# A change to a kernel

A Trainium2 kernel in Tile for eight cores. Each change is traced through the code before it is run; then its result is given, and at the end why.

## The inputs

From the reference program:

~~~python
D_MODEL = 1024
BATCH = 1
SEQ = 1024
DEPTH = 1
MIX_WIDTH = D_MODEL
POOL_WIDTH = MIX_WIDTH // 2
POOL_WINDOWS = (2, 4, 8, 16)
N_POOL_GROUPS = len(POOL_WINDOWS)
POOL_GROUP_WIDTH = POOL_WIDTH // N_POOL_GROUPS
ATTN_WIDTH = MIX_WIDTH - POOL_WIDTH
HEAD_DIM = 64
N_HEADS = ATTN_WIDTH // HEAD_DIM
IN_WIDTH = POOL_WIDTH + 3 * ATTN_WIDTH + N_HEADS
D_FF = 4 * D_MODEL
BLOCK_Q = 128
LN_EPS = 1e-5
NEG_INF = -1e30
ALPHA = float((2.0 * DEPTH) ** 0.25)
BETA = float((8.0 * DEPTH) ** -0.25)
kernel_name = "hybrid_pool_fox_postnorm_trunk"
_drawn_inputs = setup_float32
def setup_float32(seed: int = 0) -> dict:
    key = jax.random.key(0)
    ks = jax.random.split(key, 12)
    f32 = jnp.float32
    x = jax.random.normal(ks[0], (BATCH, SEQ, D_MODEL), f32)
    w_in = jax.random.normal(ks[1], (DEPTH, D_MODEL, IN_WIDTH), f32) * D_MODEL ** -0.5
    col_scale = np.ones((IN_WIDTH,), np.float32)
    col_scale[:POOL_WIDTH] = BETA
    col_scale[POOL_WIDTH + 2 * ATTN_WIDTH:POOL_WIDTH + 3 * ATTN_WIDTH] = BETA
    w_in = w_in * jnp.asarray(col_scale)
    b_f = 3.0 + 0.5 * jax.random.normal(ks[2], (DEPTH, N_HEADS), f32)
    pool_w = jax.random.normal(ks[3], (DEPTH, N_POOL_GROUPS, POOL_GROUP_WIDTH, POOL_GROUP_WIDTH), f32) * POOL_GROUP_WIDTH ** -0.5
    pool_scale = 1.0 + 0.1 * jax.random.normal(ks[4], (DEPTH, POOL_WIDTH), f32)
    w_out = jax.random.normal(ks[5], (DEPTH, MIX_WIDTH, D_MODEL), f32) * (MIX_WIDTH ** -0.5 * BETA)
    ln1_g = 1.0 + 0.05 * jax.random.normal(ks[6], (DEPTH, D_MODEL), f32)
    ln1_b = 0.02 * jax.random.normal(ks[7], (DEPTH, D_MODEL), f32)
    w_mlp1 = jax.random.normal(ks[8], (DEPTH, D_MODEL, D_FF), f32) * D_MODEL ** -0.5
    w_mlp2 = jax.random.normal(ks[9], (DEPTH, D_FF, D_MODEL), f32) * (D_FF ** -0.5 * BETA)
    ln2_g = 1.0 + 0.05 * jax.random.normal(ks[10], (DEPTH, D_MODEL), f32)
    ln2_b = 0.02 * jax.random.normal(ks[11], (DEPTH, D_MODEL), f32)
    return {"x": x, "w_in": w_in, "b_f": b_f, "pool_w": pool_w, "pool_scale": pool_scale,
            "w_out": w_out, "ln1_g": ln1_g, "ln1_b": ln1_b, "w_mlp1": w_mlp1,
            "w_mlp2": w_mlp2, "ln2_g": ln2_g, "ln2_b": ln2_b}
def setup_float32(seed=0):
    import zlib
    import numpy as np
    out = dict(_drawn_inputs(seed))
    spreads = {}
    factors = {'b_f': 32.216, 'pool_scale': 3.062, 'ln1_b': 2.752, 'ln2_b': 2.835}
    for name, (base, spread) in spreads.items():
        noise = np.random.default_rng([zlib.crc32(name.encode()), seed]).standard_normal(out[name].shape)
        drawn = base * np.exp(spread * noise) if base else spread * noise
        out[name] = __import__('jax').numpy.asarray(drawn.astype(out[name].dtype))
    for name, factor in factors.items():
        out[name] = (out[name] * factor).astype(out[name].dtype)
    return out
def setup_inputs():
    return {k: jnp.asarray(v).astype(jnp.bfloat16) for k, v in setup_float32(0).items()}
~~~

## The kernel

This version passes the check below.

~~~python
import concourse.bass as bass
import concourse.tile as tile
from concourse import mybir
ACT = mybir.ActivationFunctionType
ALU = mybir.AluOpType
AX = mybir.AxisListType
BF = mybir.dt.bfloat16
F32 = mybir.dt.float32
I32 = mybir.dt.int32
GROUP = [list(range(8))]
ALPHA = float(2.0 ** 0.25)
EPS = 1e-5
NEG = -1e30
ALL = ("core_a", "core_b", "hbm")
NC = 4
def input_shard_spec():
    return {
        "b_f": (None, ALL),
        "pool_w": (None, ("core_a", "core_b"), None, "hbm"),
        "pool_scale": (None, ALL),
        "w_out": (None, None, ALL),
        "ln1_g": (None, ALL),
        "ln1_b": (None, ALL),
        "w_mlp1": (None, None, ALL),
        "w_mlp2": (None, ALL, None),
    }
def kernel(tc, ins, outs):
    nc = tc.nc
    ds = bass.ds
    x = ins["x"][0]
    w_in, w_out = ins["w_in"][0], ins["w_out"][0]
    b_f, pool_w, pool_scale = ins["b_f"][0], ins["pool_w"][0], ins["pool_scale"][0]
    g1, b1, g2, b2 = (ins[k][0] for k in ("ln1_g", "ln1_b", "ln2_g", "ln2_b"))
    w1, w2 = ins["w_mlp1"][0], ins["w_mlp2"][0]
    out = outs[0][0]
    from contextlib import ExitStack
    es = ExitStack()
    sb = es.enter_context(tc.tile_pool(name="sb", bufs=1))
    pp = es.enter_context(tc.tile_pool(name="pp", bufs=2, space=bass.MemoryType.PSUM))
    nc.scalar.preload_act_table_set("natural_log_exp_and_others")
    ident = sb.tile([128, 128], BF, name="ident")
    nc.gpsimd.memset(ident[:], 1.0)
    nc.gpsimd.affine_select(out=ident[:], in_=ident[:], compare_op=ALU.is_equal, fill=0.0, base=0, pattern=[[-1, 128]], channel_multiplier=1)
    xs = [sb.tile([128, 1024], BF, name=f"xs{i}") for i in range(8)]
    wqk = sb.tile([128, 8, 128], BF, name="wqk")
    wvf = sb.tile([128, 8, 65], BF, name="wvf")
    wu = sb.tile([128, 8, 128], BF, name="wu")
    pw = sb.tile([128, 64], BF, name="pw")
    bf_t = sb.tile([128, 1], BF, name="bf_t")
    cols = sb.tile([128, 3], BF, name="cols")
    wo = sb.tile([128, 8, 128], BF, name="wo")
    w1s = sb.tile([128, 8, 512], BF, name="w1s")
    w2s = sb.tile([128, 4, 1024], BF, name="w2s")
    gb2 = sb.tile([4, 2, 256], BF, name="gb2")
    win_v = w_in.rearrange("(c p) n -> p c n", p=128)
    wz = sb.tile([128, 512], BF, name="wz")
    nc.vector.memset(wz[:], 0.0)
    def ldx(i):
        nc.sync.dma_start(xs[i][:], x[128 * i:128 * i + 128, :])
    ldx(0)
    nc.sync.dma_start(bf_t[:], b_f.unsqueeze(0).to_broadcast([128, 1]))
    ldx(1)
    pid = nc.sync.partition_id()
    nc.sync.dma_start(wvf[:, :, 0:64], win_v[:, :, ds(pid * 64 + 1536, 64)])
    nc.sync.dma_start(wvf[:, :, 64:65], win_v[:, :, ds(pid + 2048, 1)])
    ldx(2)
    ldx(3)
    nc.sync.dma_start(wqk[:, :, 0:64], win_v[:, :, ds(pid * 64 + 512, 64)])
    nc.sync.dma_start(wqk[:, :, 64:128], win_v[:, :, ds(pid * 64 + 1024, 64)])
    ldx(4)
    ldx(5)
    nc.sync.dma_start(wu[:], win_v[:, :, ds((pid // 2) * 128, 128)])
    nc.sync.dma_start(pw[:], pool_w[0])
    ldx(6)
    ldx(7)
    nc.sync.dma_start(cols[0:64, 0:1], pool_scale.unsqueeze(1))
    nc.sync.dma_start(cols[:, 1:2], g1.unsqueeze(1))
    nc.sync.dma_start(cols[:, 2:3], b1.unsqueeze(1))
    nc.sync.dma_start(wo[0:64], w_out[0:512, :].rearrange("(h p) n -> p h n", p=64))
    nc.sync.dma_start(wo[64:128], w_out[512:1024, :].rearrange("(h p) n -> p h n", p=64))
    nc.sync.dma_start(w1s[:], w1.rearrange("(c p) n -> p c n", p=128))
    nc.sync.dma_start(w2s[:], w2.rearrange("(c p) n -> p c n", p=128))
    nc.sync.dma_start(gb2[:, 0, :], g2.rearrange("(b c) -> b c", b=4))
    nc.sync.dma_start(gb2[:, 1, :], b2.rearrange("(b c) -> b c", b=4))
    def psT(dt=BF):
        return pp.tile([128, 1024 if dt == BF else 512], dt, name="T")
    qT = sb.tile([128, 1024], BF, name="qT")
    kT = sb.tile([128, 1024], BF, name="kT")
    R = sb.tile([128, 8, 2, 64], BF, name="R")
    U = sb.tile([128, 8, 64], BF, name="U")
    tri = sb.tile([128, 128], F32, name="tri")
    onesf = sb.tile([128, 128], F32, name="onesf")
    mask12 = sb.tile([12, 4], BF, name="mask12")
    mneg = sb.tile([128, 128], BF, name="mneg")
    mnegT = sb.tile([128, 128], BF, name="mnegT")
    D0 = sb.tile([128, 128], BF, name="D0")
    D0f = sb.tile([128, 128], BF, name="D0f")
    D1 = sb.tile([128, 128], BF, name="D1")
    colf = sb.tile([128, 3], F32, name="colf")
    ssel = sb.tile([128, 2, 2], BF, name="ssel")
    csel = sb.tile([32, 2, 128], BF, name="csel")
    grpo = sb.tile([128, 128], F32, name="grpo")
    sel4 = sb.tile([4, 32, 4], BF, name="sel4")
    eps_t = sb.tile([128, 1], F32, name="eps_t")
    vpid = nc.vector.partition_id()
    def const_a():
        nc.gpsimd.memset(tri[:], 1.0)
        nc.gpsimd.affine_select(out=tri[:], in_=tri[:], compare_op=ALU.is_ge, fill=0.0, base=0, pattern=[[1, 128]], channel_multiplier=-1)
        nc.gpsimd.memset(mneg[:], 0.0)
        nc.gpsimd.affine_select(out=mneg[:], in_=mneg[:], compare_op=ALU.is_ge, fill=NEG, base=0, pattern=[[-1, 128]], channel_multiplier=1)
        nc.gpsimd.memset(mnegT[:], 0.0)
        nc.gpsimd.affine_select(out=mnegT[:], in_=mnegT[:], compare_op=ALU.is_ge, fill=NEG, base=0, pattern=[[1, 128]], channel_multiplier=-1)
        nc.gpsimd.memset(R[:, :, 0, :], 1.0)
        nc.gpsimd.memset(onesf[:], 1.0)
        nc.gpsimd.memset(qT[64:96, :], 1.0)
        nc.gpsimd.memset(kT[64:96, :], 0.0)
        nc.gpsimd.memset(kT[96:97, :], 1.0)
        nc.vector.tensor_tensor(mask12[:], ident[0:12, 0:4], ident[0:12, 4:8], ALU.add)
        nc.vector.tensor_tensor(mask12[:], mask12[:], ident[0:12, 8:12], ALU.add)
    def const_b():
        dif_i = sb.tile([128, 128], I32, name="dif_i")
        nc.gpsimd.iota(dif_i[:], pattern=[[1, 128]], base=0, channel_multiplier=-1)
        cnt_i = sb.tile([128, 128], I32, name="cnt_i")
        nc.gpsimd.iota(cnt_i[:], pattern=[[1, 128]], base=1, channel_multiplier=0)
        wtab = sb.tile([128, 4, 3], F32, name="wtab")
        for g in range(4):
            wn = 2 << g
            nc.gpsimd.memset(wtab[:, g, 0:1], float(wn))
            nc.gpsimd.memset(wtab[:, g, 1:2], 1.0 / wn)
            nc.gpsimd.memset(wtab[:, g, 2:3], float(wn - 128))
        wsel = sb.tile([128, 3], F32, name="wsel")
        nc.vector.tensor_copy(wsel[:].unsqueeze(1), wtab[:, ds(vpid // 2, 1), :])
        dif = sb.tile([128, 128], F32, name="dif")
        nc.vector.tensor_copy(dif[:], dif_i[:])
        cnt = sb.tile([128, 128], F32, name="cnt")
        nc.vector.tensor_copy(cnt[:], cnt_i[:])
        nc.vector.tensor_scalar(cnt[:], cnt[:], wsel[:, 0:1], None, ALU.min)
        nc.vector.reciprocal(cnt[:], cnt[:])
        dt_ = sb.tile([128, 128], F32, name="dt_")
        dt2 = sb.tile([128, 128], F32, name="dt2")
        nc.vector.tensor_scalar(dt_[:], dif[:], wsel[:, 0:1], None, ALU.is_lt)
        nc.vector.scalar_tensor_tensor(dt_[:], dif[:], 0.0, dt_[:], ALU.is_ge, ALU.mult)
        nc.vector.scalar_tensor_tensor(D0[:], dt_[:], wsel[:, 1:2], ident[:], ALU.mult, ALU.subtract)
        nc.vector.tensor_tensor(dt2[:], dt_[:], cnt[:], ALU.mult)
        nc.vector.tensor_tensor(D0f[:], dt2[:], ident[:], ALU.subtract)
        nc.vector.tensor_scalar(D1[:], dif[:], wsel[:, 2:3], wsel[:, 1:2], ALU.is_lt, ALU.mult)
        nc.vector.tensor_copy(colf[0:64, 0:1], cols[0:64, 0:1])
    def const_c():
        nc.vector.tensor_copy(colf[:, 1:3], cols[:, 1:3])
        nc.gpsimd.memset(ssel[:], 0.0)
        nc.gpsimd.memset(ssel[:, 0, 0:1], 1.0)
        nc.gpsimd.memset(ssel[:, 1, 1:2], 1.0)
        nc.gpsimd.memset(csel[:], 1.0 / 1024)
        for p in range(2):
            par = ident[0:32, 0:32].rearrange("q (r p a) -> q p r a", p=2, a=2)[:, p]
            red = sb.tile([32, 1], F32, name=f"par{p}")
            nc.vector.tensor_reduce(red[:], par, AX.XY, ALU.add)
            nc.vector.tensor_scalar(csel[:, p, :], csel[:, p, :], red[:], None, ALU.mult)
        nc.gpsimd.memset(eps_t[:], EPS)
    def const_d():
        nc.gpsimd.memset(grpo[:], 0.25)
        gv = grpo[:].rearrange("p (x b) -> p x b", b=4)
        nc.gpsimd.affine_select(out=gv, in_=gv, compare_op=ALU.is_ge, fill=0.0, base=0, pattern=[[-4, 32], [0, 4]], channel_multiplier=1)
        nc.gpsimd.affine_select(out=gv, in_=gv, compare_op=ALU.is_ge, fill=0.0, base=3, pattern=[[4, 32], [0, 4]], channel_multiplier=-1)
        nc.vector.tensor_copy(sel4[:], ident[0:4, 0:4].unsqueeze(1).to_broadcast([4, 32, 4]))
    xT = sb.tile([128, 8, 1024], BF, name="xT")
    fcol = sb.tile([128, 8], F32, name="fcol")
    inc = sb.tile([128, 8], F32, name="inc")
    def tr(s):
        pT = psT()
        for c in range(8):
            nc.tensor.transpose(pT[:, 128 * c:128 * c + 128], xs[s][:, 128 * c:128 * c + 128], ident[:])
        src = pT[:].rearrange("p (c r) -> p c r", c=8)
        dst = xT[:, :, 128 * s:128 * s + 128]
        nc.vector.tensor_copy(dst[:, 0:4], src[:, 0:4])
        nc.scalar.copy(dst[:, 4:8], src[:, 4:8])
    def vf(s):
        pr = pp.tile([128, 65], F32, name="O")
        for c in range(8):
            nc.tensor.matmul(pr[:], lhsT=xT[:, c, 128 * s:128 * s + 128], rhs=wvf[:, c, :], start=(c == 0), stop=(c == 7))
        nc.vector.tensor_copy(R[:, s, 1, :], pr[:, 0:64])
        nc.vector.tensor_scalar(fcol[:, s:s + 1], pr[:, 64:65], bf_t[:], None, ALU.add)
    def qk_half(n):
        pq = pp.tile([128, 512], F32, name="M")
        cs = slice(512 * n, 512 * n + 512)
        for c in range(8):
            nc.tensor.matmul(pq[:], lhsT=wqk[:, c, :], rhs=xT[:, c, cs], start=(c == 0), stop=(c == 7))
        nc.scalar.mul(qT[0:64, cs], pq[0:64, :], 0.125)
        nc.vector.tensor_copy(kT[0:64, cs], pq[64:128, :])
    gst = {}
    def gate_a(n):
        hs = slice(4 * n, 4 * n + 4)
        f = fcol[:, hs]
        a = sb.tile([128, 4], F32, name=f"a{n}")
        nc.vector.scalar_tensor_tensor(a[:], f, -1.0, f, ALU.mult, ALU.max)
        e = sb.tile([128, 4], F32, name=f"e{n}")
        nc.scalar.activation(e[:], a[:], ACT.Exp, scale=-1.0)
        nc.scalar.activation(e[:], e[:], ACT.Ln, bias=1.0)
        ls = sb.tile([128, 4], F32, name=f"ls{n}")
        nc.vector.scalar_tensor_tensor(ls[:], f, 0.0, e[:], ALU.min, ALU.subtract)
        init = inc[:, 3:4] if n else 0.0
        nc.vector.tensor_tensor_scan(inc[:, hs], ls[:], ls[:], init, ALU.add, ALU.bypass)
        pref = sb.tile([128, 4], F32, name=f"pref{n}")
        nc.vector.tensor_tensor(pref[:], inc[:, hs], ls[:], ALU.subtract)
        gst[n] = (ls, pref)
    def gate_b(n):
        ls, pref = gst[n]
        pcf = pp.tile([128, 4], F32, name="O")
        nc.tensor.matmul(pcf[:], lhsT=tri[:], rhs=ls[:], start=True, stop=False)
        nc.tensor.matmul(pcf[:], lhsT=onesf[:], rhs=pref[:], start=False, stop=True)
        ncf = sb.tile([128, 4], F32, name=f"ncf{n}")
        nc.vector.tensor_scalar(ncf[:], pcf[:], -1.0, None, ALU.mult)
        c3 = sb.tile([128, 12], BF, name=f"c3{n}")
        r3 = sb.tile([128, 4], F32, name=f"r3{n}")
        nc.vector.tensor_copy(c3[:, 0:4], ncf[:])
        nc.vector.tensor_tensor(r3[:], ncf[:], c3[:, 0:4], ALU.subtract)
        nc.vector.tensor_copy(c3[:, 4:8], r3[:])
        nc.vector.tensor_tensor(c3[:, 8:12], r3[:], c3[:, 4:8], ALU.subtract)
        gst[n] = c3
    def gate_c(n):
        c3 = gst[n]
        pc3 = pp.tile([12, 128], BF, name="O")
        nc.tensor.transpose(pc3[:], c3[:], ident[:])
        nc.vector.tensor_tensor(
            kT[64:76, 512 * n:512 * n + 512].rearrange("p (b j) -> p b j", b=4),
            pc3[:].unsqueeze(1).to_broadcast([12, 4, 128]),
            mask12[:].unsqueeze(2).to_broadcast([12, 4, 128]),
            ALU.mult,
        )
    wuT = sb.tile([128, 1024], BF, name="wuT")
    wcu = sb.tile([128, 8, 64], BF, name="wcu")
    def pool_w_t():
        pT = psT()
        for c in range(8):
            nc.tensor.transpose(pT[:, 128 * c:128 * c + 128], wu[:, c, :], ident[:])
        nc.vector.tensor_copy(wuT[:], pT[:])
    def pool_w_m():
        pc = pp.tile([128, 8, 64], F32, name="M")
        for c in range(8):
            nc.tensor.matmul(pc[:, c, :], lhsT=wuT[:, 128 * c:128 * c + 128], rhs=pw[:], start=(c == 0), stop=(c == 7), skip_group_check=True)
        nc.scalar.copy(wcu[:], pc[:])
    def pool_proj(half):
        pu = pp.tile([128, 4, 64], F32, name="O")
        for i in range(4):
            s = 4 * half + i
            for c in range(8):
                nc.tensor.matmul(pu[:, i, :], lhsT=xT[:, c, 128 * s:128 * s + 128], rhs=wcu[:, c, :], start=(i == 0 and c == 0), stop=(i == 3 and c == 7), skip_group_check=True)
        nc.scalar.copy(U[:, 4 * half:4 * half + 4, :], pu[:])
    NSEM = 5 * NC
    mixT = [sb.tile([128, 256], BF, name=f"mixT{c}") for c in range(NC)]
    mixG = [sb.tile([128, 8, 256], BF, name=f"mixG{c}") for c in range(NC)]
    stS = [sb.tile([2, 2, 256], BF, name=f"stS{c}") for c in range(NC)]
    stG = [sb.tile([32, 256], BF, name=f"stG{c}") for c in range(NC)]
    x1S = [sb.tile([128, 256], BF, name=f"x1S{c}") for c in range(NC)]
    x1G = [sb.tile([128, 8, 256], BF, name=f"x1G{c}") for c in range(NC)]
    part = [[sb.tile([128, 1024], BF, name=f"part{c}_{j}") for j in range(2)] for c in range(NC)]
    zr = [sb.tile([128, 8, 256], BF, name=f"zr{c}") for c in range(NC)]
    oS = [sb.tile([128, 256], BF, name=f"oS{c}") for c in range(NC)]
    oG = [sb.tile([128, 8, 256], BF, name=f"oG{c}") for c in range(NC)]
    shared = mixG + stG + x1G + zr + oG
    xTs = sb.tile([128, 1024], BF, name="xTs")
    gbB = sb.tile([128, 2, 256], F32, name="gbB")
    with tc.collective(replica_groups=GROUP, shared_outs=[t[:] for t in shared], sems=NSEM) as cc:
        sems = [cc.sems[5 * c:5 * c + 5] for c in range(NC)]
        nmx, pts = {}, {}
        def s_blk(b):
            qs = slice(128 * b, 128 * b + 128)
            nk = 128 * (b + 1)
            nms = []
            for n0 in range(0, nk, 512):
                n1 = min(n0 + 512, nk)
                last = n1 == nk
                pS = pp.tile([128, 512], F32, name="S")
                nc.tensor.matmul(pS[:, 0:n1 - n0], lhsT=qT[0:76, qs], rhs=kT[0:76, n0:n1], start=True, stop=not last)
                if last:
                    nc.tensor.matmul(pS[:, nk - 128 - n0:nk - n0], lhsT=ident[:], rhs=mneg[:], start=False, stop=True)
                nm = sb.tile([128, 1], F32 if nk > 512 else BF, name=f"nm{b}_{n0}")
                nc.vector.tensor_reduce(nm[:], pS[:, 0:n1 - n0], AX.X, ALU.max, negate=True)
                nms.append(nm)
            if len(nms) == 2:
                nm = sb.tile([128, 1], BF, name=f"nmc{b}")
                nc.vector.tensor_tensor(nm[:], nms[0][:], nms[1][:], ALU.min)
            nmx[b] = nm
        def nm_row(c):
            q0 = 256 * c
            pm = pp.tile([1, 256], F32, name="O")
            for j in range(2):
                nc.tensor.matmul(pm[:, 128 * j:128 * j + 128], lhsT=nmx[2 * c + j][:], rhs=ident[:], start=(j == 0), stop=(j == 1), skip_group_check=True)
            nc.vector.tensor_copy(qT[96:97, q0:q0 + 256], pm[:])
        def st(c, k2):
            q0 = 256 * c
            nkb = 2 * c + 2
            if k2 == 0:
                pts[c] = sb.tile([128, 8, 256], BF, name="PT", bufs=2)
            PT = pts[c]
            pST = pp.tile([128, 2, 256], F32, name="S")
            for kb in (k2, k2 + 1):
                sl = slice(128 * kb, 128 * kb + 128)
                lastk = kb == nkb - 1
                qq = slice(q0 + 128, q0 + 256) if lastk else slice(q0, q0 + 256)
                dst = pST[:, 1, 0:128] if lastk else pST[:, kb - k2, :]
                nc.tensor.matmul(dst, lhsT=kT[0:97, sl], rhs=qT[0:97, qq], start=(kb == k2), stop=(kb == k2 + 1 and k2 + 2 < nkb), skip_group_check=True)
            if k2 + 2 == nkb:
                nc.tensor.matmul(pST[:, 0, 0:128], lhsT=ident[:], rhs=mnegT[:], start=False, stop=False, skip_group_check=True)
                nc.tensor.matmul(pST[:, 1, 0:128], lhsT=ident[:], rhs=mnegT[:], start=False, stop=True, skip_group_check=True)
                w = 384
            else:
                w = 512
            nc.scalar.activation(PT[:, k2:k2 + 2, :].rearrange("p a b -> p (a b)")[:, 0:w], pST[:].rearrange("p a b -> p (a b)")[:, 0:w], ACT.Exp)
        def pv(c):
            PT = pts[c]
            nkb = 2 * c + 2
            pO = pp.tile([128, 256], F32, name="O")
            for kb in range(nkb):
                lhsT = R[:, kb, :, :].rearrange("p a b -> p (a b)")
                if kb < nkb - 1:
                    nc.tensor.matmul(pO[:], lhsT=lhsT, rhs=PT[:, kb, :], start=(kb == 0), stop=False, skip_group_check=True)
                else:
                    nc.tensor.matmul(pO[:, 128:256], lhsT=lhsT, rhs=PT[:, kb, 0:128], start=False, stop=True, skip_group_check=True)
            rec = sb.tile([128, 256], F32, name="rec", bufs=2)
            nc.scalar.activation(rec[64:128, :], pO[0:64, :], ACT.Ln)
            nc.scalar.activation(rec[64:128, :], rec[64:128, :], ACT.Exp, scale=-1.0)
            nc.vector.tensor_tensor(mixT[c][64:128, :], pO[64:128, :], rec[64:128, :], ALU.mult)
        def pool_mix(c):
            pY = pp.tile([64, 256], F32, name="O")
            for j in range(2):
                b = 2 * c + j
                o_ = pY[:, 128 * j:128 * j + 128]
                nc.tensor.matmul(o_, lhsT=U[:, b, :], rhs=(D0f if b == 0 else D0)[:], start=(j == 0), stop=False, skip_group_check=True)
                if b:
                    nc.tensor.matmul(o_, lhsT=U[:, b - 1, :], rhs=D1[:], start=False, stop=(j == 1), skip_group_check=True)
            nc.vector.tensor_scalar(mixT[c][0:64, :], pY[:], colf[0:64, 0:1], None, ALU.mult)
        def send_mix(c):
            i = cc.remote_dma_broadcast_einops(mixG[c][:], mixT[c][:], remote_sem=sems[c][0], repeat="R p f -> S p R f")
            cc.wait_inc(sems[c][0], i, acquire=[mixG[c][:]])
        ys = {}
        def w_stage(c):
            pW = pp.tile([128, 256], F32, name="M")
            for h in range(8):
                nc.tensor.matmul(pW[:], lhsT=wo[:, h, :], rhs=mixG[c][:, h, :], start=(h == 0), stop=(h == 7))
            y = sb.tile([128, 256], F32, name="y", bufs=2)
            nc.vector.scalar_tensor_tensor(y[:], xTs[:, 256 * c:256 * c + 256], ALPHA, pW[:], ALU.mult, ALU.add)
            yb = sb.tile([128, 256], BF, name="yb", bufs=2)
            nc.vector.tensor_copy(yb[:], y[:])
            yq = sb.tile([128, 256], BF, name="yq", bufs=2)
            nc.scalar.activation(yq[:], y[:], ACT.Square)
            ys[c] = (y, yb, yq)
        def w_stat(c):
            y, yb, yq = ys[c]
            ps = pp.tile([2, 256], F32, name="M")
            nc.tensor.matmul(ps[:], lhsT=ssel[:, 0, :], rhs=yb[:], start=True, stop=False)
            nc.tensor.matmul(ps[:], lhsT=ssel[:, 1, :], rhs=yq[:], start=False, stop=True)
            nc.vector.tensor_copy(stS[c][:, 0, :], ps[:])
            nc.vector.tensor_tensor(stS[c][:, 1, :], ps[:], stS[c][:, 0, :], ALU.subtract)
            i = cc.remote_dma_broadcast_einops(stG[c][:], stS[c][:], remote_sem=sems[c][1], repeat="R p a f -> S (R p a) f")
            cc.wait_inc(sems[c][1], i, acquire=[stG[c][:]])
        def ln1_stage(c):
            y = ys[c][0]
            pm = pp.tile([128, 2, 256], F32, name="M")
            for k in range(2):
                nc.tensor.matmul(pm[:, k, :], lhsT=csel[:, k, :], rhs=stG[c][:], start=(k == 0), stop=(k == 1), skip_group_check=True)
            mu2 = sb.tile([128, 256], F32, name="mu2", bufs=2)
            nc.scalar.activation(mu2[:], pm[:, 0, :], ACT.Square)
            t = sb.tile([128, 256], F32, name="t", bufs=2)
            nc.vector.tensor_tensor(t[:], y[:], pm[:, 0, :], ALU.subtract)
            var = sb.tile([128, 256], F32, name="var", bufs=2)
            nc.vector.tensor_tensor(var[:], pm[:, 1, :], mu2[:], ALU.subtract)
            nc.vector.tensor_scalar(var[:], var[:], 0.0, None, ALU.max)
            nc.scalar.activation(var[:], var[:], ACT.Ln, bias=eps_t[:])
            nc.scalar.activation(var[:], var[:], ACT.Exp, scale=-0.5)
            nc.vector.tensor_tensor(t[:], t[:], var[:], ALU.mult)
            nc.vector.tensor_scalar(x1S[c][:], t[:], colf[:, 1:2], colf[:, 2:3], ALU.mult, ALU.add)
            i = cc.remote_dma_broadcast_einops(x1G[c][:], x1S[c][:], remote_sem=sems[c][2], repeat="R p f -> S p R f")
            cc.wait_inc(sems[c][2], i, acquire=[x1G[c][:]])
        xrow = {}
        def resid(c):
            pT = pp.tile([128, 2, 128], BF, name="T")
            xr = sb.tile([128, 2, 128], BF, name="xr", bufs=2)
            for j in range(2):
                nc.tensor.transpose(pT[:, j, :], x1S[c][:, 128 * j:128 * j + 128], ident[:])
            nc.scalar.mul(xr[:], pT[:], ALPHA)
            xrow[c] = xr
        hts = {}
        def mlp1(c, f2):
            if f2 == 0:
                hts[c] = sb.tile([128, 4, 256], BF, name="hT", bufs=2)
            hT = hts[c]
            pH = pp.tile([128, 2, 256], F32, name="S")
            for i in range(2):
                f = 2 * f2 + i
                for k in range(8):
                    nc.tensor.matmul(pH[:, i, :], lhsT=w1s[:, k, 128 * f:128 * f + 128], rhs=x1G[c][:, k, :], start=(i == 0 and k == 0), stop=(i == 1 and k == 7), skip_group_check=True)
            rl = sb.tile([128, 2, 256], BF, name="rl", bufs=2)
            nc.scalar.activation(rl[:], pH[:], ACT.Relu)
            nc.vector.tensor_tensor(hT[:, 2 * f2:2 * f2 + 2, :], rl[:], rl[:], ALU.mult)
        def mlp2(c, j):
            hT = hts[c]
            for n in range(2):
                pz = pp.tile([128, 512], F32, name="T")
                for f in range(4):
                    nc.tensor.matmul(pz[:], lhsT=hT[:, f, 128 * j:128 * j + 128], rhs=w2s[:, f, 512 * n:512 * n + 512], start=(f == 0), stop=(f == 3))
                if n:
                    nc.scalar.copy(part[c][j][:, 512:1024], pz[:])
                else:
                    nc.vector.tensor_copy(part[c][j][:, 0:512], pz[:])
            pd = part[c][j][:].rearrange("p (s q) -> p s q", s=8)[:, ds(vpid, 1), :]
            nc.vector.tensor_tensor(pd, pd, xrow[c][:, j:j + 1, :], ALU.add)
            rs_tot[c] = rs_tot.get(c, 0) + cc.remote_dma_broadcast_einops(
                zr[c][64 * j:64 * j + 64, :, :], part[c][j][:].rearrange("p (b q) -> p b q", b=4), remote_sem=sems[c][3],
                rearrange="R (S a) b c -> S (a b) R c")
            if j:
                cc.wait_inc(sems[c][3], rs_tot[c], acquire=[zr[c][:]])
        rs_tot = {}
        def mlp(c):
            mlp1(c, 0)
            mlp1(c, 1)
            mlp2(c, 0)
            mlp2(c, 1)
        l2 = {}
        def ln2_a(c):
            pz = pp.tile([128, 256], F32, name="O")
            for r in range(8):
                nc.tensor.matmul(pz[:], lhsT=ident[:], rhs=zr[c][:, r, :], start=(r == 0), stop=(r == 7))
            st = sb.tile([128, 6], F32, name="st", bufs=2)
            nc.vector.bn_stats(st[:], pz[:])
            mv = sb.tile([128, 2], F32, name="mv", bufs=2)
            l2[c] = (pz, mv)
            nc.vector.bn_aggr(mv[:], st[:])
            nc.vector.scalar_tensor_tensor(mv[:, 1:2], mv[:, 0:1], mv[:, 0:1], mv[:, 1:2], ALU.mult, ALU.add)
        def ln2_b(c):
            pz, mv = l2[c]
            pg = pp.tile([128, 2], F32, name="O")
            nc.tensor.matmul(pg[:], lhsT=grpo[:], rhs=mv[:], start=True, stop=True)
            mg = sb.tile([128, 2], F32, name="mg", bufs=2)
            nc.vector.tensor_copy(mg[:], pg[:])
            m2 = sb.tile([128, 1], F32, name="m2", bufs=2)
            nc.vector.tensor_tensor(m2[:], mg[:, 0:1], mg[:, 0:1], ALU.mult)
            nc.vector.tensor_scalar(m2[:], mg[:, 1:2], m2[:], 0.0, ALU.subtract, ALU.max)
            nc.scalar.activation(m2[:], m2[:], ACT.Ln, bias=eps_t[:])
            nc.scalar.activation(m2[:], m2[:], ACT.Exp, scale=-0.5)
            o1 = sb.tile([128, 256], F32, name="o1", bufs=2)
            nc.vector.scalar_tensor_tensor(o1[:], pz[:], mg[:, 0:1], gbB[:, 0, :], ALU.subtract, ALU.mult)
            nc.vector.scalar_tensor_tensor(oS[c][:], o1[:], m2[:], gbB[:, 1, :], ALU.mult, ALU.add)
            i = cc.remote_dma_broadcast_einops(oG[c][:], oS[c][:], remote_sem=sems[c][4], repeat="R p f -> S p R f")
            cc.wait_inc(sems[c][4], i, acquire=[oG[c][:]])
            for j in range(2):
                r0 = 256 * c + 128 * j
                dst = out[r0:r0 + 128, :].rearrange("(S a) (b q) -> (a b) S q", S=8, b=4)
                (nc.sync if j else nc.scalar).dma_start(dst, oG[c][64 * j:64 * j + 64, :, :])
        es2 = ExitStack()
        es2.enter_context(tc.manual_schedule(engines={mybir.EngineType.PE}))
        pw0 = pp.tile([128, 512], F32, name="S")
        for i in range(5):
            nc.tensor.matmul(pw0[:], lhsT=wz[:, 0:128], rhs=wz[:], start=(i == 0), stop=(i == 4))
        tr(0)
        tr(1)
        vf(0)
        vf(1)
        tr(2)
        vf(2)
        tr(3)
        vf(3)
        const_a()
        gate_a(0)
        qk_half(0)
        tr(4)
        gate_b(0)
        vf(4)
        tr(5)
        vf(5)
        gate_c(0)
        s_blk(0)
        s_blk(1)
        pool_w_t()
        s_blk(2)
        s_blk(3)
        nm_row(0)
        tr(6)
        st(0, 0)
        nm_row(1)
        pool_w_m()
        vf(6)
        st(1, 0)
        st(1, 2)
        tr(7)
        pv(0)
        pool_proj(0)
        const_b()
        pv(1)
        vf(7)
        pool_mix(0)
        send_mix(0)
        gate_a(1)
        qk_half(1)
        nc.vector.tensor_copy(xTs[:].unsqueeze(1), xT[:, ds(vpid, 1), :])
        pool_mix(1)
        send_mix(1)
        gate_b(1)
        pool_proj(1)
        const_c()
        gate_c(1)
        s_blk(4)
        s_blk(5)
        w_stage(0)
        nm_row(2)
        s_blk(6)
        w_stat(0)
        s_blk(7)
        st(2, 0)
        w_stage(1)
        st(2, 2)
        nm_row(3)
        st(2, 4)
        ln1_stage(0)
        w_stat(1)
        st(3, 0)
        pv(2)
        pool_mix(2)
        send_mix(2)
        st(3, 2)
        st(3, 4)
        st(3, 6)
        ln1_stage(1)
        pv(3)
        pool_mix(3)
        send_mix(3)
        resid(0)
        w_stage(2)
        const_d()
        mlp1(0, 0)
        w_stat(2)
        w_stage(3)
        mlp1(0, 1)
        w_stat(3)
        ln1_stage(2)
        resid(1)
        mlp2(0, 0)
        ln1_stage(3)
        mlp2(0, 1)
        pgb = pp.tile([128, 2, 256], F32, name="M")
        nc.tensor.matmul(pgb[:].rearrange("p a b -> p (a b)"), lhsT=sel4[:].rearrange("p a b -> p (a b)"), rhs=gb2[:].rearrange("p a b -> p (a b)"), start=True, stop=True)
        nc.scalar.copy(gbB[:], pgb[:])
        mlp1(1, 0)
        mlp1(1, 1)
        resid(2)
        resid(3)
        mlp2(1, 0)
        ln2_a(0)
        mlp2(1, 1)
        ln2_b(0)
        mlp1(2, 0)
        mlp1(2, 1)
        ln2_a(1)
        mlp2(2, 0)
        ln2_b(1)
        mlp2(2, 1)
        mlp1(3, 0)
        mlp1(3, 1)
        ln2_a(2)
        mlp2(3, 0)
        ln2_b(2)
        mlp2(3, 1)
        ln2_a(3)
        ln2_b(3)
        es2.close()
    es.close()
~~~

## The check

Each version is built for the chip and then run in the instruction-level simulator with its race detector on. The run must end, and the outputs must be finite and agree with the reference within bounds. A version can fail by a data race, a semaphore race, a deadlock, NaN or inf, wrong values, a read of memory that it has not written, or a refusal by the build. The simulator fills memory that was never written with NaN and refuses most reads of bytes that still belong to an earlier tile. Tile gives a tile its slot at its first write; tiles of one tag take their slots in the order in which the code first writes them, while other ready work may be reordered; a deadlock over slots is found when the kernel is built. The race detector takes semaphore waits and drains, with what follows from them, as order. Queue order serves between TensorE's matmuls and transposes, except in the row-tile case below; on another engine it does not order a compute instruction's write after an earlier compute instruction's read, whatever the distance. It also counts as data races, when nothing orders them, two engines on one PSUM bank and 32-partition quadrant, reads included; two matmuls from different row tiles of one tiling mode into one bank and quadrant; and two Pool instructions in which different Q7 cores both read or both write the same 16 partitions, the cores being counted from each operand's start partition. A wait on an engine's compute instruction covers its earlier compute instructions. Most reads of SBUF or PSUM bytes last written under another tensor's name are refused, padding included.

## Change 1, to the kernel above

~~~diff
--- before.py
+++ after.py
@@ -53,6 +53,7 @@
     w2s = sb.tile([128, 4, 1024], BF, name="w2s")
     gb2 = sb.tile([4, 2, 256], BF, name="gb2")
     win_v = w_in.rearrange("(c p) n -> p c n", p=128)
+    vpid = nc.vector.partition_id()
     wz = sb.tile([128, 512], BF, name="wz")
     nc.vector.memset(wz[:], 0.0)
     def ldx(i):
@@ -69,10 +70,10 @@
     nc.sync.dma_start(wqk[:, :, 64:128], win_v[:, :, ds(pid * 64 + 1024, 64)])
     ldx(4)
     ldx(5)
+    ldx(6)
+    ldx(7)
     nc.sync.dma_start(wu[:], win_v[:, :, ds((pid // 2) * 128, 128)])
     nc.sync.dma_start(pw[:], pool_w[0])
-    ldx(6)
-    ldx(7)
     nc.sync.dma_start(cols[0:64, 0:1], pool_scale.unsqueeze(1))
     nc.sync.dma_start(cols[:, 1:2], g1.unsqueeze(1))
     nc.sync.dma_start(cols[:, 2:3], b1.unsqueeze(1))
@@ -102,67 +103,66 @@
     grpo = sb.tile([128, 128], F32, name="grpo")
     sel4 = sb.tile([4, 32, 4], BF, name="sel4")
     eps_t = sb.tile([128, 1], F32, name="eps_t")
-    vpid = nc.vector.partition_id()
-    def const_a():
-        nc.gpsimd.memset(tri[:], 1.0)
-        nc.gpsimd.affine_select(out=tri[:], in_=tri[:], compare_op=ALU.is_ge, fill=0.0, base=0, pattern=[[1, 128]], channel_multiplier=-1)
-        nc.gpsimd.memset(mneg[:], 0.0)
-        nc.gpsimd.affine_select(out=mneg[:], in_=mneg[:], compare_op=ALU.is_ge, fill=NEG, base=0, pattern=[[-1, 128]], channel_multiplier=1)
-        nc.gpsimd.memset(mnegT[:], 0.0)
-        nc.gpsimd.affine_select(out=mnegT[:], in_=mnegT[:], compare_op=ALU.is_ge, fill=NEG, base=0, pattern=[[1, 128]], channel_multiplier=-1)
-        nc.gpsimd.memset(R[:, :, 0, :], 1.0)
-        nc.gpsimd.memset(onesf[:], 1.0)
-        nc.gpsimd.memset(qT[64:96, :], 1.0)
-        nc.gpsimd.memset(kT[64:96, :], 0.0)
-        nc.gpsimd.memset(kT[96:97, :], 1.0)
-        nc.vector.tensor_tensor(mask12[:], ident[0:12, 0:4], ident[0:12, 4:8], ALU.add)
-        nc.vector.tensor_tensor(mask12[:], mask12[:], ident[0:12, 8:12], ALU.add)
+    g_ = nc.gpsimd
+    dif_i = sb.tile([128, 128], I32, name="dif_i")
+    g_.iota(dif_i[:], pattern=[[1, 128]], base=0, channel_multiplier=-1)
+    cnt_i = sb.tile([128, 128], I32, name="cnt_i")
+    g_.iota(cnt_i[:], pattern=[[1, 128]], base=1, channel_multiplier=0)
+    wtab = sb.tile([128, 4, 3], F32, name="wtab")
+    for g in range(4):
+        wn = 2 << g
+        g_.memset(wtab[:, g, 0:1], float(wn))
+        g_.memset(wtab[:, g, 1:2], 1.0 / wn)
+        g_.memset(wtab[:, g, 2:3], float(wn - 128))
+    g_.memset(R[:, :, 0, :], 1.0)
+    g_.memset(tri[:], 1.0)
+    g_.affine_select(out=tri[:], in_=tri[:], compare_op=ALU.is_ge, fill=0.0, base=0, pattern=[[1, 128]], channel_multiplier=-1)
+    g_.memset(onesf[:], 1.0)
+    g_.memset(kT[64:96, :], 0.0)
+    g_.memset(kT[96:97, :], 1.0)
+    g_.memset(qT[64:96, :], 1.0)
+    g_.memset(mneg[:], 0.0)
+    g_.affine_select(out=mneg[:], in_=mneg[:], compare_op=ALU.is_ge, fill=NEG, base=0, pattern=[[-1, 128]], channel_multiplier=1)
+    g_.memset(mnegT[:], 0.0)
+    g_.affine_select(out=mnegT[:], in_=mnegT[:], compare_op=ALU.is_ge, fill=NEG, base=0, pattern=[[1, 128]], channel_multiplier=-1)
+    g_.memset(ssel[:], 0.0)
+    g_.memset(ssel[:, 0, 0:1], 1.0)
+    g_.memset(ssel[:, 1, 1:2], 1.0)
+    g_.memset(csel[:], 1.0 / 1024)
+    g_.memset(eps_t[:], EPS)
+    g_.memset(grpo[:], 0.25)
+    gv = grpo[:].rearrange("p (x b) -> p x b", b=4)
+    g_.affine_select(out=gv, in_=gv, compare_op=ALU.is_ge, fill=0.0, base=0, pattern=[[-4, 32], [0, 4]], channel_multiplier=1)
+    g_.affine_select(out=gv, in_=gv, compare_op=ALU.is_ge, fill=0.0, base=3, pattern=[[4, 32], [0, 4]], channel_multiplier=-1)
+    nc.vector.tensor_tensor(mask12[:], ident[0:12, 0:4], ident[0:12, 4:8], ALU.add)
+    nc.vector.tensor_tensor(mask12[:], mask12[:], ident[0:12, 8:12], ALU.add)
+    nc.vector.tensor_copy(sel4[:], ident[0:4, 0:4].unsqueeze(1).to_broadcast([4, 32, 4]))
+    dif = sb.tile([128, 128], F32, name="dif")
+    nc.vector.tensor_copy(dif[:], dif_i[:])
+    cnt = sb.tile([128, 128], F32, name="cnt")
+    nc.vector.tensor_copy(cnt[:], cnt_i[:])
+    wsel = sb.tile([128, 3], F32, name="wsel")
+    dt_ = sb.tile([128, 128], F32, name="dt_")
+    dt2 = sb.tile([128, 128], F32, name="dt2")
     def const_b():
-        dif_i = sb.tile([128, 128], I32, name="dif_i")
-        nc.gpsimd.iota(dif_i[:], pattern=[[1, 128]], base=0, channel_multiplier=-1)
-        cnt_i = sb.tile([128, 128], I32, name="cnt_i")
-        nc.gpsimd.iota(cnt_i[:], pattern=[[1, 128]], base=1, channel_multiplier=0)
-        wtab = sb.tile([128, 4, 3], F32, name="wtab")
-        for g in range(4):
-            wn = 2 << g
-            nc.gpsimd.memset(wtab[:, g, 0:1], float(wn))
-            nc.gpsimd.memset(wtab[:, g, 1:2], 1.0 / wn)
-            nc.gpsimd.memset(wtab[:, g, 2:3], float(wn - 128))
-        wsel = sb.tile([128, 3], F32, name="wsel")
         nc.vector.tensor_copy(wsel[:].unsqueeze(1), wtab[:, ds(vpid // 2, 1), :])
-        dif = sb.tile([128, 128], F32, name="dif")
-        nc.vector.tensor_copy(dif[:], dif_i[:])
-        cnt = sb.tile([128, 128], F32, name="cnt")
-        nc.vector.tensor_copy(cnt[:], cnt_i[:])
         nc.vector.tensor_scalar(cnt[:], cnt[:], wsel[:, 0:1], None, ALU.min)
-        nc.vector.reciprocal(cnt[:], cnt[:])
-        dt_ = sb.tile([128, 128], F32, name="dt_")
-        dt2 = sb.tile([128, 128], F32, name="dt2")
         nc.vector.tensor_scalar(dt_[:], dif[:], wsel[:, 0:1], None, ALU.is_lt)
         nc.vector.scalar_tensor_tensor(dt_[:], dif[:], 0.0, dt_[:], ALU.is_ge, ALU.mult)
         nc.vector.scalar_tensor_tensor(D0[:], dt_[:], wsel[:, 1:2], ident[:], ALU.mult, ALU.subtract)
+        nc.vector.tensor_scalar(D1[:], dif[:], wsel[:, 2:3], wsel[:, 1:2], ALU.is_lt, ALU.mult)
+    def const_b2():
+        nc.vector.reciprocal(cnt[:], cnt[:])
         nc.vector.tensor_tensor(dt2[:], dt_[:], cnt[:], ALU.mult)
         nc.vector.tensor_tensor(D0f[:], dt2[:], ident[:], ALU.subtract)
-        nc.vector.tensor_scalar(D1[:], dif[:], wsel[:, 2:3], wsel[:, 1:2], ALU.is_lt, ALU.mult)
+    def const_c():
         nc.vector.tensor_copy(colf[0:64, 0:1], cols[0:64, 0:1])
-    def const_c():
         nc.vector.tensor_copy(colf[:, 1:3], cols[:, 1:3])
-        nc.gpsimd.memset(ssel[:], 0.0)
-        nc.gpsimd.memset(ssel[:, 0, 0:1], 1.0)
-        nc.gpsimd.memset(ssel[:, 1, 1:2], 1.0)
-        nc.gpsimd.memset(csel[:], 1.0 / 1024)
         for p in range(2):
             par = ident[0:32, 0:32].rearrange("q (r p a) -> q p r a", p=2, a=2)[:, p]
             red = sb.tile([32, 1], F32, name=f"par{p}")
             nc.vector.tensor_reduce(red[:], par, AX.XY, ALU.add)
             nc.vector.tensor_scalar(csel[:, p, :], csel[:, p, :], red[:], None, ALU.mult)
-        nc.gpsimd.memset(eps_t[:], EPS)
-    def const_d():
-        nc.gpsimd.memset(grpo[:], 0.25)
-        gv = grpo[:].rearrange("p (x b) -> p x b", b=4)
-        nc.gpsimd.affine_select(out=gv, in_=gv, compare_op=ALU.is_ge, fill=0.0, base=0, pattern=[[-4, 32], [0, 4]], channel_multiplier=1)
-        nc.gpsimd.affine_select(out=gv, in_=gv, compare_op=ALU.is_ge, fill=0.0, base=3, pattern=[[4, 32], [0, 4]], channel_multiplier=-1)
-        nc.vector.tensor_copy(sel4[:], ident[0:4, 0:4].unsqueeze(1).to_broadcast([4, 32, 4]))
     xT = sb.tile([128, 8, 1024], BF, name="xT")
     fcol = sb.tile([128, 8], F32, name="fcol")
     inc = sb.tile([128, 8], F32, name="inc")
@@ -180,11 +180,16 @@
             nc.tensor.matmul(pr[:], lhsT=xT[:, c, 128 * s:128 * s + 128], rhs=wvf[:, c, :], start=(c == 0), stop=(c == 7))
         nc.vector.tensor_copy(R[:, s, 1, :], pr[:, 0:64])
         nc.vector.tensor_scalar(fcol[:, s:s + 1], pr[:, 64:65], bf_t[:], None, ALU.add)
-    def qk_half(n):
-        pq = pp.tile([128, 512], F32, name="M")
+    pqs = {}
+    def qk_half(n, part):
         cs = slice(512 * n, 512 * n + 512)
-        for c in range(8):
+        if part == 0:
+            pqs[n] = pp.tile([128, 512], F32, name="M")
+        pq = pqs[n]
+        for c in range(4 * part, 4 * part + 4):
             nc.tensor.matmul(pq[:], lhsT=wqk[:, c, :], rhs=xT[:, c, cs], start=(c == 0), stop=(c == 7))
+        if part == 0:
+            return
         nc.scalar.mul(qT[0:64, cs], pq[0:64, :], 0.125)
         nc.vector.tensor_copy(kT[0:64, cs], pq[64:128, :])
     gst = {}
@@ -196,6 +201,11 @@
         e = sb.tile([128, 4], F32, name=f"e{n}")
         nc.scalar.activation(e[:], a[:], ACT.Exp, scale=-1.0)
         nc.scalar.activation(e[:], e[:], ACT.Ln, bias=1.0)
+        gst[n] = e
+    def gate_a2(n):
+        hs = slice(4 * n, 4 * n + 4)
+        f = fcol[:, hs]
+        e = gst[n]
         ls = sb.tile([128, 4], F32, name=f"ls{n}")
         nc.vector.scalar_tensor_tensor(ls[:], f, 0.0, e[:], ALU.min, ALU.subtract)
         init = inc[:, 3:4] if n else 0.0
@@ -253,7 +263,7 @@
     stG = [sb.tile([32, 256], BF, name=f"stG{c}") for c in range(NC)]
     x1S = [sb.tile([128, 256], BF, name=f"x1S{c}") for c in range(NC)]
     x1G = [sb.tile([128, 8, 256], BF, name=f"x1G{c}") for c in range(NC)]
-    part = [[sb.tile([128, 1024], BF, name=f"part{c}_{j}") for j in range(2)] for c in range(NC)]
+    part = [[sb.tile([128, 1024], BF, name=f"xs{2 * c + j}") for j in range(2)] for c in range(NC)]
     zr = [sb.tile([128, 8, 256], BF, name=f"zr{c}") for c in range(NC)]
     oS = [sb.tile([128, 256], BF, name=f"oS{c}") for c in range(NC)]
     oG = [sb.tile([128, 8, 256], BF, name=f"oG{c}") for c in range(NC)]
@@ -317,9 +327,13 @@
                     nc.tensor.matmul(pO[:], lhsT=lhsT, rhs=PT[:, kb, :], start=(kb == 0), stop=False, skip_group_check=True)
                 else:
                     nc.tensor.matmul(pO[:, 128:256], lhsT=lhsT, rhs=PT[:, kb, 0:128], start=False, stop=True, skip_group_check=True)
-            rec = sb.tile([128, 256], F32, name="rec", bufs=2)
+            rec = sb.tile([128, 256], F32, name="rec", bufs=4)
             nc.scalar.activation(rec[64:128, :], pO[0:64, :], ACT.Ln)
             nc.scalar.activation(rec[64:128, :], rec[64:128, :], ACT.Exp, scale=-1.0)
+            pos[c] = (pO, rec)
+        pos = {}
+        def pv2(c):
+            pO, rec = pos[c]
             nc.vector.tensor_tensor(mixT[c][64:128, :], pO[64:128, :], rec[64:128, :], ALU.mult)
         def pool_mix(c):
             pY = pp.tile([64, 256], F32, name="O")
@@ -338,11 +352,11 @@
             pW = pp.tile([128, 256], F32, name="M")
             for h in range(8):
                 nc.tensor.matmul(pW[:], lhsT=wo[:, h, :], rhs=mixG[c][:, h, :], start=(h == 0), stop=(h == 7))
-            y = sb.tile([128, 256], F32, name="y", bufs=2)
+            y = sb.tile([128, 256], F32, name="y", bufs=4)
             nc.vector.scalar_tensor_tensor(y[:], xTs[:, 256 * c:256 * c + 256], ALPHA, pW[:], ALU.mult, ALU.add)
-            yb = sb.tile([128, 256], BF, name="yb", bufs=2)
+            yb = sb.tile([128, 256], BF, name="yb", bufs=4)
             nc.vector.tensor_copy(yb[:], y[:])
-            yq = sb.tile([128, 256], BF, name="yq", bufs=2)
+            yq = sb.tile([128, 256], BF, name="yq", bufs=4)
             nc.scalar.activation(yq[:], y[:], ACT.Square)
             ys[c] = (y, yb, yq)
         def w_stat(c):
@@ -361,13 +375,17 @@
                 nc.tensor.matmul(pm[:, k, :], lhsT=csel[:, k, :], rhs=stG[c][:], start=(k == 0), stop=(k == 1), skip_group_check=True)
             mu2 = sb.tile([128, 256], F32, name="mu2", bufs=2)
             nc.scalar.activation(mu2[:], pm[:, 0, :], ACT.Square)
-            t = sb.tile([128, 256], F32, name="t", bufs=2)
+            t = sb.tile([128, 256], F32, name="t", bufs=4)
             nc.vector.tensor_tensor(t[:], y[:], pm[:, 0, :], ALU.subtract)
-            var = sb.tile([128, 256], F32, name="var", bufs=2)
+            var = sb.tile([128, 256], F32, name="var", bufs=4)
             nc.vector.tensor_tensor(var[:], pm[:, 1, :], mu2[:], ALU.subtract)
             nc.vector.tensor_scalar(var[:], var[:], 0.0, None, ALU.max)
             nc.scalar.activation(var[:], var[:], ACT.Ln, bias=eps_t[:])
             nc.scalar.activation(var[:], var[:], ACT.Exp, scale=-0.5)
+            l1[c] = (t, var)
+        l1 = {}
+        def ln1_b(c):
+            t, var = l1[c]
             nc.vector.tensor_tensor(t[:], t[:], var[:], ALU.mult)
             nc.vector.tensor_scalar(x1S[c][:], t[:], colf[:, 1:2], colf[:, 2:3], ALU.mult, ALU.add)
             i = cc.remote_dma_broadcast_einops(x1G[c][:], x1S[c][:], remote_sem=sems[c][2], repeat="R p f -> S p R f")
@@ -375,7 +393,7 @@
         xrow = {}
         def resid(c):
             pT = pp.tile([128, 2, 128], BF, name="T")
-            xr = sb.tile([128, 2, 128], BF, name="xr", bufs=2)
+            xr = sb.tile([128, 2, 128], BF, name="xr", bufs=4)
             for j in range(2):
                 nc.tensor.transpose(pT[:, j, :], x1S[c][:, 128 * j:128 * j + 128], ident[:])
             nc.scalar.mul(xr[:], pT[:], ALPHA)
@@ -392,6 +410,10 @@
                     nc.tensor.matmul(pH[:, i, :], lhsT=w1s[:, k, 128 * f:128 * f + 128], rhs=x1G[c][:, k, :], start=(i == 0 and k == 0), stop=(i == 1 and k == 7), skip_group_check=True)
             rl = sb.tile([128, 2, 256], BF, name="rl", bufs=2)
             nc.scalar.activation(rl[:], pH[:], ACT.Relu)
+            rls[c, f2] = rl
+        rls = {}
+        def sq(c, f2):
+            rl, hT = rls[c, f2], hts[c]
             nc.vector.tensor_tensor(hT[:, 2 * f2:2 * f2 + 2, :], rl[:], rl[:], ALU.mult)
         def mlp2(c, j):
             hT = hts[c]
@@ -440,6 +462,9 @@
             nc.scalar.activation(m2[:], m2[:], ACT.Exp, scale=-0.5)
             o1 = sb.tile([128, 256], F32, name="o1", bufs=2)
             nc.vector.scalar_tensor_tensor(o1[:], pz[:], mg[:, 0:1], gbB[:, 0, :], ALU.subtract, ALU.mult)
+            l2[c] = (o1, m2)
+        def ln2_c(c):
+            o1, m2 = l2[c]
             nc.vector.scalar_tensor_tensor(oS[c][:], o1[:], m2[:], gbB[:, 1, :], ALU.mult, ALU.add)
             i = cc.remote_dma_broadcast_einops(oG[c][:], oS[c][:], remote_sem=sems[c][4], repeat="R p f -> S p R f")
             cc.wait_inc(sems[c][4], i, acquire=[oG[c][:]])
@@ -448,119 +473,143 @@
                 dst = out[r0:r0 + 128, :].rearrange("(S a) (b q) -> (a b) S q", S=8, b=4)
                 (nc.sync if j else nc.scalar).dma_start(dst, oG[c][64 * j:64 * j + 64, :, :])
         es2 = ExitStack()
-        es2.enter_context(tc.manual_schedule(engines={mybir.EngineType.PE}))
+        E = mybir.EngineType
+        es2.enter_context(tc.manual_schedule(engines={E.PE, E.DVE, E.Activation, E.Pool}))
         pw0 = pp.tile([128, 512], F32, name="S")
-        for i in range(5):
-            nc.tensor.matmul(pw0[:], lhsT=wz[:, 0:128], rhs=wz[:], start=(i == 0), stop=(i == 4))
+        for i in range(7):
+            nc.tensor.matmul(pw0[:], lhsT=wz[:, 0:128], rhs=wz[:], start=(i == 0), stop=(i == 6))
         tr(0)
         tr(1)
         vf(0)
         vf(1)
+        const_b()
         tr(2)
         vf(2)
         tr(3)
         vf(3)
-        const_a()
         gate_a(0)
-        qk_half(0)
+        qk_half(0, 0)
+        gate_a2(0)
+        gate_b(0)
+        qk_half(0, 1)
         tr(4)
-        gate_b(0)
+        gate_c(0)
+        tr(5)
         vf(4)
-        tr(5)
-        vf(5)
-        gate_c(0)
         s_blk(0)
         s_blk(1)
-        pool_w_t()
+        vf(5)
         s_blk(2)
         s_blk(3)
+        tr(6)
         nm_row(0)
-        tr(6)
+        vf(6)
+        tr(7)
+        nm_row(1)
         st(0, 0)
-        nm_row(1)
+        vf(7)
+        gate_a(1)
+        st(1, 0)
+        qk_half(1, 0)
+        st(1, 2)
+        gate_a2(1)
+        pool_w_t()
+        pv(0)
+        gate_b(1)
         pool_w_m()
-        vf(6)
-        st(1, 0)
-        st(1, 2)
-        tr(7)
-        pv(0)
+        qk_half(1, 1)
+        const_b2()
+        gate_c(1)
+        pv2(0)
         pool_proj(0)
-        const_b()
+        const_c()
         pv(1)
-        vf(7)
         pool_mix(0)
         send_mix(0)
-        gate_a(1)
-        qk_half(1)
-        nc.vector.tensor_copy(xTs[:].unsqueeze(1), xT[:, ds(vpid, 1), :])
+        s_blk(4)
+        s_blk(5)
+        pv2(1)
         pool_mix(1)
         send_mix(1)
-        gate_b(1)
+        nm_row(2)
+        nc.vector.tensor_copy(xTs[:].unsqueeze(1), xT[:, ds(vpid, 1), :])
         pool_proj(1)
-        const_c()
-        gate_c(1)
-        s_blk(4)
-        s_blk(5)
+        s_blk(6)
         w_stage(0)
-        nm_row(2)
-        s_blk(6)
-        w_stat(0)
         s_blk(7)
         st(2, 0)
-        w_stage(1)
+        w_stat(0)
         st(2, 2)
         nm_row(3)
+        w_stage(1)
         st(2, 4)
-        ln1_stage(0)
         w_stat(1)
         st(3, 0)
         pv(2)
+        st(3, 2)
+        st(3, 4)
+        ln1_stage(0)
+        pv2(2)
         pool_mix(2)
         send_mix(2)
-        st(3, 2)
-        st(3, 4)
         st(3, 6)
-        ln1_stage(1)
         pv(3)
+        ln1_b(0)
+        pv2(3)
         pool_mix(3)
         send_mix(3)
+        ln1_stage(1)
+        w_stage(2)
+        ln1_b(1)
         resid(0)
-        w_stage(2)
-        const_d()
+        w_stat(2)
+        resid(1)
         mlp1(0, 0)
-        w_stat(2)
         w_stage(3)
+        sq(0, 0)
         mlp1(0, 1)
         w_stat(3)
         ln1_stage(2)
-        resid(1)
+        sq(0, 1)
+        ln1_b(2)
         mlp2(0, 0)
         ln1_stage(3)
+        ln1_b(3)
         mlp2(0, 1)
         pgb = pp.tile([128, 2, 256], F32, name="M")
         nc.tensor.matmul(pgb[:].rearrange("p a b -> p (a b)"), lhsT=sel4[:].rearrange("p a b -> p (a b)"), rhs=gb2[:].rearrange("p a b -> p (a b)"), start=True, stop=True)
         nc.scalar.copy(gbB[:], pgb[:])
         mlp1(1, 0)
-        mlp1(1, 1)
+        sq(1, 0)
         resid(2)
         resid(3)
+        mlp1(1, 1)
+        sq(1, 1)
+        ln2_a(0)
         mlp2(1, 0)
-        ln2_a(0)
+        ln2_b(0)
+        ln2_c(0)
         mlp2(1, 1)
-        ln2_b(0)
         mlp1(2, 0)
+        sq(2, 0)
         mlp1(2, 1)
+        sq(2, 1)
         ln2_a(1)
         mlp2(2, 0)
         ln2_b(1)
+        ln2_c(1)
         mlp2(2, 1)
         mlp1(3, 0)
+        sq(3, 0)
         mlp1(3, 1)
+        sq(3, 1)
         ln2_a(2)
         mlp2(3, 0)
         ln2_b(2)
+        ln2_c(2)
         mlp2(3, 1)
         ln2_a(3)
         ln2_b(3)
+        ln2_c(3)
         es2.close()
     es.close()
~~~

### Trace

1. Hunks in order.
- `vpid` is read earlier; `ldx(6)`, `ldx(7)` go before the `wu` and `pw` loads.
- The Pool constants (`dif_i`, `cnt_i`, `wtab`, `tri`, `mneg`, `csel`, `grpo` and others) leave `const_a` to `const_d` and are written up front, with `mask12`, `sel4`, `dif`, `cnt`. `const_b` is split by `const_b2`; the `colf[0:64, 0:1]` copy goes to `const_c`.
- `qk_half` is split into `part` 0 and 1 over one "M" tile; `gate_a` is split by `gate_a2`.
- `part` tiles take the names `xs0` to `xs7`, [128,1024] bf16.
- `pv2`, `ln1_b`, `sq`, `ln2_c` are split out; `rec`, `y`, `yb`, `yq`, `t`, `var`, `xr` go to `bufs=4`.
- `manual_schedule` covers PE, DVE, Activation and Pool; there are seven warm-up matmuls; the calls are reordered.

2. Constants: does each byte exist before its first read? `const_b` reads `wtab[:, ds(vpid // 2, 1), :]`, written by `g_.memset(wtab[:, g, ...])` for g = 0..3, all columns 0..2. It reads `dif` and `cnt`, copied from the iota tiles above. It then takes the min into `cnt`. `const_b2` does the reciprocal, `dt2`, `D0f`; it is called after `qk_half(1, 1)`, well before `pool_mix(0)`, the first reader of `D0f`. `D0` and `D1` come from `const_b`. `const_c` scales `csel` after its memset and before `ln1_stage(0)`, and writes all `colf` parts before `pool_mix(0)`. `ssel`, `eps_t`, `grpo` and `sel4` precede every reader. Each value equals the old one.

3. Pool: do two instructions touch one 16-partition block from different cores? In-place pairs such as `tri`, `mneg`, `grpo` start at partition 0 both times, so core k meets core k's own data. `kT[64:96]` and `kT[96:97]` are disjoint partitions. `ssel` is rewritten from partition 0. This closes on the start partitions.

4. Names and dictionaries. `gate_a` puts `e` in `gst[n]`; `gate_a2` reads it and its kept tail stores `(ls, pref)`, which `gate_b` unpacks. Calls run `gate_a`, `gate_a2`, `gate_b`, `gate_c` for both n. `pos`, `l1`, `rls` are bound in the body before any call. `l2[c]` holds `(pz, mv)` until `ln2_b` replaces it with `(o1, m2)` for `ln2_c`. The parameter `part` in `qk_half` only shadows locally.

5. Does `qk_half` still accumulate correctly? Part 0 runs c = 0..3 with start at c = 0; part 1 runs c = 4..7 with stop at 7, in the same tile. Between the parts for n = 1 come `st(1, 2)` ("S"), `pool_w_t` ("T"), `pv(0)` and `gate_b(1)` ("O"), `pool_w_m` (the other "M" slot). The Trainium skill states a first matmul clears written bits only in its own 2 KiB bank and quadrants, so the open sum keeps its bits. `pool_w_m` needs the slot of `pqs[0]`, whose two readers were emitted in `qk_half(0, 1)`. Closed.

6. `part` under the `xs` tags, one slot each. `xs[2c+j]` is last read in `tr(2c+j)`; the last is `tr(7)`. The first `part` write is in `mlp2(0, 0)`, much later. Each part is fully rewritten: columns 0..511 by DVE, 512..1023 by ACT, before `pd` and the remote DMA read it. The new tile has its own writes, so no old bytes are read. `part` is only a source of the remote DMA and is not in `shared`. Closed.

7. Four in-order queues: is any read ahead of its producer in program order?
- First s half: `gate_c(0)` and `qk_half(0, 1)` precede `s_blk(0)`; `nm_row(0)` precedes `st(0, 0)`.
- Middle: `tr(7)` precedes `qk_half(1, 0)`; `gate_c(1)` and `qk_half(1, 1)` precede `s_blk(4)`; `nm_row(2)` precedes `st(2, 0)`; `nm_row(3)` precedes `st(3, 0)`; `pool_proj(1)` precedes `pool_mix(2)`; `xTs` precedes `w_stage(0)`.
- Last: `ln1_b(3)` precedes `resid(3)`; `sq(3, 1)` precedes `mlp2(3, 0)`; `mlp2(3, 1)` precedes `ln2_a(3)`.
Data dependences all point backward, remote ones included: every core sends in the same order and each wait follows its own send. The ACT DMA in `ln2_c(0)` may block ACT on `oG[0]`, but peers' sends for c = 0 need only earlier program work.

8. In-order queues against slots: can a first write need a slot whose last reader comes later? SBUF: `PT` has two; `st(2, 0)` follows `pv(0)`, `st(3, 0)` follows `pv(1)`. `hT` has two; `mlp1(2, 0)` follows `mlp2(0, 1)`. `rl` has two, each squared before the second next. `rec`, `y`, `t`, `var`, `xr` have four for four chunks. `mv`, `m2`, `o1` are consumed before reuse.

9. PSUM "O", two slots, where `pv` now holds `pO` until `pv2`. For c = 0 the order is `pv(0)`, `gate_b(1)`, `gate_c(1)`, `pv2(0)`. Let `pO` sit in slot A and `pcf` in B. `ncf` on DVE reads `pcf` and frees B. Then `pc3` needs a slot while A is still held. If slots went by strict rotation, `pc3` would want A: the transpose would wait for `pv2(0)`, which sits behind `gate_c(1)` on DVE, a cycle. Slots are taken from the free pool at first write, and B is free by then, so `pc3` takes B. `pv2(0)` then frees A. Live tiles never exceed two. The closing line is `nc.vector.tensor_scalar(ncf[:], pcf[:], ...)`, the only read of `pcf`, ahead of `gate_c(1)`. This rests on free-pool choice, a residual risk.

10. Other "O" spans. `pv(1)` A, `pool_mix(0)` B, `pv2(1)` before `pool_mix(1)`: two live. `pv(2)` to `pv2(2)` has only "S" and "M" work. `pv(3)` to `pv2(3)` has no "O" tile. `ln2_a(0)` holds `pz`, `ln2_b(0)` adds `pg`: two live, `pz` freed by `o1` before `ln2_a(1)`. "T", "S" and "M" tiles are read at once in the calls that finish them.

11. PSUM conflicts from the split: ACT reads `pO[0:64]`, then `pv2` reads `pO[64:128]` after the second ACT op on `rec`, and in other quadrants. Operand legality is unchanged: `pv2` has one PSUM input, and its SBUF input also starts at partition 64. Tile still emits the same-engine waits.

12. Space: eight parts of 2 KiB vanish, 16 KiB less. Added per partition: `rec` 2, `y` 2, `yb` 1, `yq` 1, `t` 2, `var` 2, `xr` 1, 11 KiB in all. The total shrinks.

13. Weighing: no value, race or data-order fault was found. The riskiest new access is the `pc3` transpose while `pO` of chunk 0 is held; it closes on the freed `pcf` slot. A build-time slot deadlock there is the remaining alternative. The forecast is a pass.

Verdict before the run: it passes the check (chance of passing: 75 in 100).

### Result

The version passed the check.

## Why change 1 passed

A near version deadlocked:

~~~text
concourse.bass_interp.DeadlockException: Deadlock detected!
Tile xr_1101 (needed by I-1104, InstActivation from kernel.py::399) is waiting for a slot of tag 'xr' (without tag= or offset=, a tile's tag is its name) of pool 'sb' (bufs=2); all of that tag's slots are held by xr_1096, xr_943.
If the tiles on a line above must be live at the same time, raise bufs= for their tag or give some of them another tag.
Core 0, ins I-1123, InstActivation from kernel.py::412 deadlocked waiting for instruction I-1104, InstActivation from kernel.py::399 to start in instruction I-1123
[cut]
~~~

From that version to this one (the hunks that bear on the fault; 4 others are left out):

~~~diff
--- before.py
+++ after.py
@@ -394,5 +394,5 @@
         def resid(c):
             pT = pp.tile([128, 2, 128], BF, name="T")
-            xr = sb.tile([128, 2, 128], BF, name="xr", bufs=2)
+            xr = sb.tile([128, 2, 128], BF, name="xr", bufs=4)
             for j in range(2):
                 nc.tensor.transpose(pT[:, j, :], x1S[c][:, 128 * j:128 * j + 128], ident[:])
~~~

The place most likely to break was a rotating SBUF tag whose slots fill before a held tile is released. The change puts Activation, DVE and Pool in written order beside PE, and keeps `resid(2)` and `resid(3)` written before `mlp2(1, 0)`, now also ahead of `mlp1(1, 1)`. `xr` of chunk 0 is last read in `mlp2(0, 1)`, but `xr` of chunk 1 is read by the `xrow[c]` add in `mlp2(1, 0)` and `mlp2(1, 1)`, after `resid(3)`. So chunks 1, 2 and 3 need three `xr` tiles live at once.

`xr = sb.tile([128, 2, 128], BF, name="xr", bufs=4)` gives each chunk its own slot.

The near version kept `bufs=2`. Its message says `xr_1101`, first written by I-1104, an activation, waits while `xr_1096` and `xr_943` hold both slots. Those are likely chunks 3, 2 and 1: `nc.scalar.mul(xr[:], pT[:], ALPHA)` of `resid(3)` stalls, and I-1123, likely the Relu of `mlp1(1, 1)`, waits behind it. The Relu feeds `sq(1, 1)` and `mlp2(1, 0)`, which alone can start freeing chunk 1's slot. That is a cycle.

The rule, from the message and the code: tiles live together in a fixed engine order need that many slots. The other raised tags and the `xs` renaming are not what the message names.

On a chip. No chip run of this version is shown, and a pass in the simulator leaves that open.

The trace in hindsight. The forecast was right. Step 8 decided it, with "four for four chunks" covering `xr`, though it never showed that two would fail; step 13 ranked the `pc3` slot above it.

Step 12's "11 KiB in all" is right: `xr` is [128, 2, 128] bf16, 512 bytes, so two more slots add 1 KiB; `rec`, `y`, `t`, `var` add 2 KiB each and `yb`, `yq` 1 KiB each: 8 + 2 + 1 = 11 KiB.

Step 10 holds, though "read at once in the calls that finish them" passes over `pw0`, an "S" tile that nobody reads and that no later line uses.

Step 3 closes too soon. `kT[64:96]` and `qT[64:96]` start at partition 64, so cores 0 and 1 write partitions that cores 4 and 5 write in memsets from partition 0, such as that of `onesf`. The step does not say what orders those pairs; the pass shows only that the detector reported none.

The pass settles step 9's doubt about the free-slot choice for `pc3`.

To carry over. When a change fixes the written order on more engines, and producers are written ahead of older tiles' last readers, count the tiles of each tag live together at that point against its `bufs`.
